# A change to a kernel

A Trainium2 kernel in raw Bass. Each change is traced through the code before it is run; then its result is given, and at the end why.

## The inputs

From the reference program:

~~~python
D_MODEL = 1024
BATCH = 1
SEQ = 512
DEPTH = 1
CHUNK = 64
A_HEADS = D_MODEL // 128
A_HEAD_DIM = 64
A_LEFT_CHUNKS = 8
A_BAND = A_LEFT_CHUNKS + 1
A_MAX_REL = 128
B_HEADS = D_MODEL // 128
B_Q_LORA = D_MODEL // 4
B_KV_LORA = D_MODEL // 8
B_NOPE = 64
B_ROPE = 32
B_V_DIM = 64
B_QK_DIM = B_NOPE + B_ROPE
ROPE_THETA = 10000.0
Q_BLOCK = 128
A_WIDTH = A_HEADS * A_HEAD_DIM
B_WIDTH = B_HEADS * B_V_DIM
D_MIX = A_WIDTH + B_WIDTH
IN_COLS = 3 * A_WIDTH + B_Q_LORA + B_KV_LORA + B_ROPE
D_FF = ((8 * D_MODEL // 3 + 127) // 128) * 128
EPS = 1e-6
NEG_INF = -1e30
CONV_WIDTH = D_MODEL // 2
RWKV_WIDTH = D_MODEL - CONV_WIDTH
RWKV_HEAD = 64
RWKV_HEADS = RWKV_WIDTH // RWKV_HEAD
CONV_K = 31
DECAY_LORA = 64
A_LORA = 64
GATE_LORA = 160
D_FF_2 = 2816
FFN_CONV_K = 3
N_RWKV_IN = 3 * RWKV_WIDTH + DECAY_LORA + A_LORA + GATE_LORA
N_IN = 2 * CONV_WIDTH + N_RWKV_IN
RMS_EPS = 1e-6
LN_EPS = 1e-5
LNX_EPS = 64e-5
_drawn_inputs = setup_inputs
def setup_inputs(seed=0):
    out = dict(first_inputs(seed))
    for name, value in second_inputs(seed + 1).items():
        if name != "x":
            out[name + "_2"] = value
    return out
def setup_inputs(seed=0):
    import zlib
    import numpy as np
    out = dict(_drawn_inputs(seed))
    spreads = {}
    factors = {'mix_norm': 4.59,
     'a_q_norm': 8.0,
     'a_k_norm': 8.0,
     'b_q_lat_norm': 8.0,
     'b_kv_lat_norm': 7.97,
     'b_q_nope_norm': 8.0,
     'b_q_rope_norm': 8.0,
     'b_k_nope_norm': 8.0,
     'b_k_rope_norm': 8.0,
     'ffn2_norm': 2.696,
     'mix_pre_g_2': 2.737,
     'mix_post_g_2': 3.769,
     'conv_dw_b_2': 7.093,
     'conv_ln_g_2': 15.96,
     'conv_ln_b_2': 37.096,
     'w2_2': 5.873,
     'k_k_2': 39.82,
     'k_a_2': 3.992,
     'lnx_g_2': 18.68,
     'lnx_b_2': 50.85,
     'ffn_pre_g_2': 2.869,
     'ffn_post_g_2': 4.144,
     'ffn_dw_b_2': 7.506}
    for name, (base, spread) in spreads.items():
        noise = np.random.default_rng([zlib.crc32(name.encode()), seed]).standard_normal(out[name].shape)
        drawn = base * np.exp(spread * noise) if base else spread * noise
        out[name] = __import__('jax').numpy.asarray(drawn.astype(out[name].dtype))
    for name, factor in factors.items():
        out[name] = (out[name] * factor).astype(out[name].dtype)
    return out
~~~

## The kernel

This version passes the check below. Parts that the changes do not touch are left out, as marked.

~~~python
from contextlib import ExitStack
import numpy as np
import concourse.bass as bass
from concourse import mybir
P = 128
T = 512
NT = T // P
D = 1024
KD = D // P
DFF = 2816
KF = DFF // P
CH = 64
NC = T // CH
RING = 4
SLAB = KD * P
DOWN_CUT = [(0, 8), (8, 16), (16, 22)]
CONV_K = 31
# ... lines 18 to 28 left out
    at, n = {}, 0
    for name, count in items:
        at[name] = n
# ... lines 32 to 41 left out
            ("ffn_dw_w", 3 * 2 * KF), ("ffn_dw_b", 2 * KF)]
VEC_AT, N_VEC = starts(VEC_COLS)
BOTH_COLS = [("ident", 128), ("head2", 2), ("ones", 1)]
BLOCK1_COLS = [("head4", 4), ("quarter", 1), ("swap", 128), ("maskq", 128), ("maskk", 64)]
BLOCK2_COLS = [("eye64", 64), ("su", 64), ("iu", 64), ("niu", 64), ("np0", 64), ("nq0", 64),
               ("off32", 64), ("off64", 64), ("center", 128), ("block", 128), ("mean512", 128), ("keep", 512)]
BOTH_AT, N_BOTH = starts(BOTH_COLS)
BLOCK1_AT, N_BLOCK1 = starts(BLOCK1_COLS)
BLOCK2_AT, N_BLOCK2 = starts(BLOCK2_COLS)
HI_AT = {"ffn1": 0, "mix": 1, "ffn2": 2, "mixpre": 3, "ffnpre": 4}
SCALED_AT = {"ffn1": 0, "mix": 1, "ffn2": 2, "mixpre": 3, "mixpost": 4, "ffnpre": 5, "ffnpost": 6}
# ... lines 53 to 60 stand in the diff
    for half, step in order:
        for g in range(2):
            for item in step.split():
                parts = item.split("+")
                unit += unit % 2 if len(parts) == 2 else 0
                made += 1
                for i, name in enumerate(parts):
                    plan[half, name, g] = (made, unit % 6, i, len(parts))
                unit += len(parts)
    return plan
RK_PLAN = recurrence_plan()
LORA = [(0, 0, 4), (0, 1, 5), (0, 2, 4), (1, 0, 5), (1, 1, 4), (1, 2, 5), (2, 2, 6), (3, 2, 7),
        (2, 0, 6), (3, 0, 7), (2, 1, 6), (3, 1, 7)]
LORA_AT = {(G, i): n + 1 for n, (G, i, _) in enumerate(LORA)}
IN1_RAW = ["cq0", "cq1", "ckv0", "kr0"] + [f"qa{j}" for j in range(4)] + [f"ka{j}" for j in range(4)]
LATENT_RAW = ["qn0", "qn1", "qn2", "qn3", "qr0", "qr1", "kn0", "kn1", "kn2", "kn3"]
def constants():
    p = np.arange(P)
    t = np.arange(CH)
    s = p[:, None] % CH
    c = {
        "ident": np.eye(P), "swap": np.eye(P)[:, (p // 32) * 32 + (p + 16) % 32],
        "head2": p[:, None] // 64 == np.arange(2), "head4": p[:, None] // 32 == np.arange(4),
        "ones": np.ones((P, 1)), "quarter": p[:, None] < 32,
        "eye64": s == t, "su": s < t, "iu": s <= t, "niu": -1.0 * (s <= t),
# ... lines 86 to 88 left out
        "keep": np.broadcast_to(np.arange(T) % CH != 0, (P, T)),
# ... lines 90 to 92 left out
        "maskq": np.broadcast_to(p[None, :] < CH, (P, P)),
        "maskk": np.full((P, CH), -1e30),
    }
    tables = [np.ascontiguousarray(np.concatenate([np.asarray(c[k]).astype(np.float32) for k, _ in cols], 1))
# ... lines 97 to 103 left out
def build(nc, x_in, slabs, ada_in, vec_in, both_in, block1_in, block2_in, rope_in, relb_in, lora_in, g2b_in,
          y_out):
    ctx = ExitStack()
    with ctx:
        base = -(-nc.sbuf_base // 64) * 64
        cursor = [base]
        def place(name, cols, dt=F32, offset=None):
            if offset is None:
# ... lines 112 to 114 left out
        def tiles(t, n, w=T):
# ... lines 116 to 121 left out
        vec_t, both_t = place("vec", N_VEC), place("both", N_BOTH)
# ... lines 123 to 134 left out
        def slot(name, at, n, dt=F32, w=T):
# ... lines 136 to 146 left out
        arena_t = place("in_arena", 2 * KF * T, offset=arena)
        in_arena = tiles(arena_t, 2 * KF)
        in_h = tiles(place("in_h", 2 * KD * T, offset=h_at), 2 * KD)
        conv_in, conv_out, conv_gate = tiles(arena_t, 4, T + 32), in_arena[:, 5:9, :], in_arena[:, 9:10, :]
        rk_r, rk_k, rk_v = (in_arena[:, 10 + 4 * i:14 + 4 * i, :] for i in range(3))
        rk_w, rk_a, rk_g, mP, mQ, mR, mO1, mO2, rk_b, lora, lora_act = (
            in_arena[:, 22 + 2 * i:24 + 2 * i, :] for i in range(11))
        tokV, tokK, mMT, mMR, tokB, mAR, tokQ, mX = (in_h[:, 2 * i:2 * i + 2, :] for i in range(8))
        mZ = rk_a
        gate = [rk_g[:, 0, :], rk_g[:, 1, :], conv_gate[:, 0, :], tmp[:, 4, :]]
        decay_at = ((conv_out[:, 0:2, :], conv_out[:, 2:4, :], mQ), (mMR, mAR, tokQ))
        key_at, prepare_at = (mP, mMT), (mQ, tokK)
        mG, mHD = mO1, mO2
        g2b, lora_act2 = g2b_t, tmp[:, 5, :]
        shift = tmp_t[:, 2 * T:2 * T + 2 * 516].rearrange("p (n w) -> p n w", n=2)
        def of_half(m, half):
            return m[:, 2 * half:2 * half + 2, :]
# ... lines 164 to 166 left out
        bank = [bank_pair[i // 2][:, T * (i % 2):T * (i % 2) + T] for i in range(8)]
        def vec(k, j=0, n=1):
            return vec_t[:, VEC_AT[k] + j:VEC_AT[k] + j + n]
        def const(k):
            for t, at, cols in ((both_t, BOTH_AT, BOTH_COLS), (block1_t, BLOCK1_AT, BLOCK1_COLS),
                                (block2_t, BLOCK2_AT, BLOCK2_COLS)):
                if k in at:
                    return t[:, at[k]:at[k] + dict(cols)[k]]
        ident = const("ident")
        mod = mod_t[:, 0:48]
        gs = {"mixpre": mod_t[:, 48:56], "ffnpre": mod_t[:, 56:64]}
        gp = {"mixpost": mod_t[:, 64:72], "ffnpost": mod_t[:, 72:80]}
        shf = {"mixpre": mod_t[:, 0:8], "ffnpre": mod_t[:, 24:32]}
        n_std, n_rs = small_t[:, 0:4], small_t[:, 4:8]
        both_ms, both_std, both_rs2, both_rs = (small_t[:, 8 + 4 * i:12 + 4 * i] for i in range(4))
        silc, mod_product = tmp_t[:, 2 * T:4 * T], tmp_t[:, 4 * T:6 * T]
        hd_rs = {"lat": small_t[:, 16:28], "main": small_t[:, 28:92], "up": small_t[:, 92:188]}
        gain_q = small_t[:, 200:203]
        row_max, row_nmax, row_sum = small_t[:, 188:192], small_t[:, 192:196], small_t[:, 196:200]
        d_end, omka = small_t[:, 216:232], small_t[:, 232:236]
        sems = {}
        def S(name):
# ... lines 189 to 199 stand in the diff
                return bank[b].rearrange("p (c t) -> p c t", c=NC)
            return bank_pair[b // 2][:, :].rearrange("p (c n t) -> p c n t", c=NC, n=2)[:, :, part, :]
        def spread_bank(r):
            return 7 if r >= 11 else 6 if r % 2 == 0 else 4
        def rows(m, g=slice(None)):
            return m[:, g, :].rearrange("p (c t) -> p c t", c=NC)
        def every_chunk(t64):
            return t64.unsqueeze(1).to_broadcast([P, NC, CH])
        block = ctx.enter_context(nc.Block())
        @block.sync
        def _(sp):
            for dst, src in ((both_t, both_in), (vec_t, vec_in)):
                sp.dma_start(dst[:, :], src).then_inc(S("tables_in"), 16)
# ... lines 213 to 226 left out
        def _(pool):
            def split(n, r, loads, first=False):
                pool.wait_ge(S(f"w_raw_in{r}"), loads)
                if not first:
# ... lines 231 to 235 left out
            for r in range(RING):
                split(r, r, 16, first=True)
# ... lines 238 to 241 left out
        def _(pe):
            mm = nc.tensor.matmul
            def passes(out, hi, lo, rhs_hi, rhs_lo, start, stop):
                mm(out, hi, rhs_hi, start=start, stop=False, skip_group_check=True)
                mm(out, hi, rhs_lo, start=False, stop=False, skip_group_check=True)
                return mm(out, lo, rhs_hi, start=False, stop=stop, skip_group_check=True)
            def product(out, n, r, act_h, act_l, ks=range(KD), first=0, start=True, stop=True, wait_k=None, at_slab=0):
                pe.wait_ge(S("w_split"), n + 1)
                for i, k in enumerate(ks):
                    if wait_k is not None:
# ... lines 252 to 255 left out
                    last = passes(out, hi, lo, act_h[:, first + k, :], act_l[:, first + k, :], a, b)
                return last
            def first_two(at, wait_k, wait_bank, late=None):
                for k in range(KD):
                    if late and k == 5:
                        norm_stats(late)
                    for n in range(2):
# ... lines 263 to 268 left out
                        last = passes(bank[n], w_hi[:, r, w], w_lo[:, r, w], h_hi[:, k, :], h_lo[:, k, :], k == 0, k == KD - 1)
                        if k == KD - 1:
                            last.then_inc(S("slab_done"), 1)
                if late:
                    norm_spread(late)
            def turned_passes(out, act_h, act_l, k, t, r, half, start, stop):
                tok, w = slice(P * t, P * t + P), slice(T * half, T * half + T)
                mm(out, act_h[:, k, tok], w_hi[:, r, w], start=start, stop=False, skip_group_check=True)
                mm(out, act_h[:, k, tok], w_lo[:, r, w], start=False, stop=False, skip_group_check=True)
                return mm(out, act_l[:, k, tok], w_hi[:, r, w], start=False, stop=stop, skip_group_check=True)
            def stat(out, square, mask, start, width):
                for t in range(NT):
                    last = mm(out[:, width * t:width * t + width], square[:, P * t:P * t + P], mask,
                              start=start and t == 0, stop=True, skip_group_check=True)
                return last
            def spread(out, cols, heads):
                w = P // heads
                for t in range(NT):
                    for e in range(heads):
                        c = cols[:, heads * t + e:heads * t + e + 1].to_broadcast([P, w])
                        if heads == 1:
                            last = nc.tensor.transpose(out[:, P * t:P * t + P], c, ident)
                        else:
                            last = mm(out[w * e:w * e + w, P * t:P * t + P], c, ident, start=True, stop=True,
                                      skip_group_check=True)
                return last
            def norm_stats(name):
                if name == "ffnpre":
                    for j in range(KD):
                        pe.wait_ge(S("pre_square"), j + 1)
                        stat(bank[7], tmp[:, j % 4, :], const("ones"), j == 0, 1).then_inc(S("pre_stat"), 1)
# ... lines 300 to 302 left out
                stat(bank[7], tmp[:, 4, :], const("ones"), True, 1).then_inc(S("norm_stat"), 1)
                pe.wait_ge(S("norm_square"), 8 * q + 8)
                stat(bank[7], tmp[:, 1, :], const("ones"), False, 1).then_inc(S("norm_stat"), 1)
            def gained_stats():
                pe.wait_ge(S("gained_acc"), 6)
                stat(bank[4], tmp[:, 5, :], const("ones"), True, 1).then_inc(S("gained_stat"), 1)
                pe.wait_ge(S("gained_square"), 8)
                stat(bank[4], tmp[:, 3, :], const("ones"), False, 1).then_inc(S("gained_stat"), 1)
# ... lines 311 to 317 left out
            def gate_up(name, o, norm):
                at = SLAB_AT[name]
                def pair(i, u):
# ... lines 321 to 325 left out
                pair(0, 1)
                with pe.Fori(1, KF // 2) as i:
                    pair(i, 0)
                    pair(i, 1)
            def down(name, o, done, done_at, norm):
                at = SLAB_AT[name]
                for m in range(KD):
# ... lines 333 to 338 left out
                    for s, (k0, k1) in enumerate(DOWN_CUT):
# ... lines 340 to 358 left out
            def head_stat(name, bk, col, mask, width, start):
# ... lines 360 to 362 left out
                stat(bank[bk][:, col:col + NT * width], tmp[:, raw_n[0] % 2, :], const(mask)[:, 0:width], start, width)\
# ... lines 364 to 378 left out
            for m in range(16):
# ... lines 380 to 385 left out
                elif m >= 12:
                    pe.wait_ge(S("w_split"), at + m + 1)
                    for k in (2 * (m - 12), 2 * (m - 12) + 1):
                        for t in range(NT):
                            if k == 0:
                                pe.wait_ge(S("in1_raw"), 9 + t)
                            last = turned_passes(bank[t], h_hi, h_lo, k, t, (at + m) % RING, k % 2, k == 0, k == KD - 1)
# ... lines 393 to 396 left out
                    last.then_inc(S("slab_done"), 1)
# ... lines 398 to 405 left out
            for t in range(14):
                if t < 6:
                    n = SLAB_AT["uq"] + t // 3
                    ks, first, a_hi, a_lo = range(2), 2 * (t % 3), cq_hi, cq_lo
                else:
                    n = SLAB_AT["ukv"]
                    ks, first, a_hi, a_lo = range(1), t - 6, ckv_hi, ckv_lo
# ... lines 413 to 420 left out
                for k in ks:
                    w = slice(P * (first + k), P * (first + k) + P)
                    if t < 10:
                        last = passes(bank[t % 4], w_hi[:, r, w], w_lo[:, r, w], a_hi[:, k, :], a_lo[:, k, :],
                                      k == 0, k == len(ks) - 1)
                    else:
                        last = turned_passes(bank[t % 4], a_hi, a_lo, 0, t - 10, r, 1, True, True)
                last.then_inc(S("slab_done" if t in (2, 5, 13) else "latent_mm"), 1)
# ... lines 429 to 439 left out
            def late_norm(j):
                if j < 10:
# ... lines 442 to 444 left out
                    head_spread(hd_rs["up"][:, at:at + NT * heads], heads)
# ... lines 446 to 450 left out
                mm(bank[7], const("swap"), m, start=True, stop=True).then_inc(S("swapped"), 1)
            def scores(s):
                h, q = divmod(s, NT)
                e, j, out = h % 2, (h % 8) // 2, bank[s % 3]
                L, e64 = P * (q + 1), slice(CH * e, CH * e + CH)
# ... lines 456 to 463 left out
                if h < 8:
                    mm(out[:, 0:L], qa[e64, j, qs], ka[e64, j, 0:L], start=True, stop=True).then_inc(S("scores"), 1)
                    return
                e32 = slice(32 * (h % 4), 32 * (h % 4) + 32)
                mm(out[:, 0:L], qn[e64, j, qs], kn[e64, j, 0:L], start=True, stop=False, skip_group_check=True)
                mm(out[:, 0:L], qr[e32, (h - 8) // 4, qs], kr[e32, 0, 0:L], start=False, stop=False,
                   skip_group_check=True, tile_position=(32 * (h % 4), 0))
                e1 = slice(32 * (h % 4), 32 * (h % 4) + 1)
                mm(out[:, L - CH:L], const("maskq")[e1, :], const("maskk")[e1, :], start=False, stop=True,
                   skip_group_check=True, tile_position=(32 * (h % 4), 0)).then_inc(S("scores"), 1)
            def turn(s):
# ... lines 475 to 477 left out
                for kt in range(s % NT + 1):
                    last = nc.tensor.transpose(bank[3 + s % 2][:, P * kt:P * kt + P], prob[:, s % 3, P * kt:P * kt + P], ident)
                last.then_inc(S("turned"), 1)
            def values(h):
                pe.wait_ge(S("probT"), NT * h + NT)
# ... lines 483 to 485 left out
                for kt in range(NT):
                    last = mm(bank[5 + (h // 2) % 2][CH * (h % 2):CH * (h % 2) + CH, P * kt:T],
                              v[:, kt, CH * (h % 8):CH * (h % 8) + CH], probT[:, NT * (h % 2) + kt, P * kt:T],
                              start=kt == 0, stop=kt == NT - 1, skip_group_check=True)
                last.then_inc(S("values"), 1)
            scores(0)
            for s in range(16 * NT + 2):
                if s + 1 < 16 * NT:
                    scores(s + 1)
                if s >= 2:
# ... lines 496 to 498 left out
                    if (s - 2) % NT == 0 and s > 2:
                        values((s - 2) // NT - 1)
# ... lines 501 to 508 left out
            pe.wait_ge(S("probT"), 16 * NT)
# ... lines 510 to 512 left out
            at = SLAB_AT["in2"]
            def project(m):
                if m >= 4:
                    pe.wait_ge(S("in2_raw"), m - 3 if m <= 18 else 16 + (m - 19) // 2)
                product(bank[m % 4], at + m, (at + m) % RING, h_hi, h_lo).then_inc(S("slab_done"), 1)
            last_use = {}
            def free_banks(name, g, half):
                _, b, _, parts = RK_PLAN[half, name, g]
                for bk in range(b, b + parts):
                    if bk in last_use:
                        before, value = last_use[bk]
# ... lines 524 to 549 stand in the diff
                for n in range(n0, n1):
                    G, i, b = LORA[n]
                    fs = slice(P * G, P * G + P)
                    if n == 0:
                        pe.wait_ge(S("lora_in"), 48)
                        pe.wait_ge(S("lora_act"), 3)
                    if n >= 2:
                        pe.wait_ge(S("lora_out"), n - 1)
                    out = bank[b]
                    if n == 0:
                        pe.wait_ge(S("x_final"), 8)
                    if i < 2:
                        r = slice(CH * i, CH * i + CH)
                        mm(out[:, :], lora[r, 0, fs], lora_act[r, 0, :], start=True, stop=True).then_inc(S("lora_mm"), 1)
                    else:
                        mm(out[:, :], lora[:, 1, fs], lora_act[:, 1, :], start=True, stop=False)
                        mm(out[:, :], g2b[0:32, fs], lora_act2[0:32, :], start=False, stop=True).then_inc(S("lora_mm"), 1)
            def key_norms(half):
                for g in range(2):
                    pe.wait_ge(S("rk_ksq"), 2 * half + g + 1)
                    if half:
                        pe.wait_ge(S("lora_out"), 10)
                    mm(bank[6 + g][:, :], const("block"), tmp[:, g, :], start=True, stop=True).then_inc(S("rk_kst"), 1)
            def bonus_sum(half, g):
                pe.wait_ge(S("rk_bz"), 2 * half + g + 1)
                if half == 0:
                    pe.wait_ge(S("lora_out"), 6)
                else:
                    pe.wait_ge(S("rk_out"), 2)
                mm(bank[4 + 2 * half + g], const("block"), mR[:, g, :], start=True, stop=True).then_inc(S("rk_bsum"), 1)
# ... lines 580 to 586 stand in the diff
                    made_plain("d", const("center"), mP, g, half)
                for g in range(2):
                    pe.wait_ge(S("rk_dsq"), 2 * half + g + 1)
                    pe.wait_ge(S("lora_out"), 12)
                    mm(bank[6 + g][:, :], const("block"), tmp[:, 2 + g, :], start=True, stop=True).then_inc(S("rk_dst"), 1)
            def recurrence(half):
                r_, k_, v_ = (of_half(m, half) for m in (rk_r, rk_k, rk_v))
# ... lines 594 to 635 stand in the diff
                    key_norms(1)
# ... lines 637 to 660 stand in the diff
                    pe.wait_ge(S("rk_kn"), 4)
                for c in range(1, NC - 1):
                    for g in range(2):
                        if c == 1:
                            ready("hd", g, half)
                            ready("g", g, half)
                            if half:
                                pe.wait_ge(S("conv_t"), 4)
                        else:
# ... lines 670 to 694 stand in the diff
                out = bank[b]
                mm(out[:, :], lhs, rhs[:, g, :], start=True, stop=True).then_inc(S("rk_mm"), 1)
            def conv_mean():
                pe.wait_ge(S("rk_bonus"), 4)
                for j in range(4):
                    pe.wait_ge(S("conv"), 4 * (CONV_K - 1) + j + 1)
                    last = mm(bank[6][:, :], const("mean512"), conv_out[:, j, :], start=j == 0, stop=j == 3)
                last.then_inc(S("conv_mean"), 1)
            def conv_stats():
                for j in range(4):
                    pe.wait_ge(S("conv_square"), j + 1)
                    stat(bank[7], tmp[:, j, :], const("ones"), j == 0, 1).then_inc(S("conv_stat"), 1)
# ... lines 707 to 730 left out
            for m in range(NT):
                product(bank[m], at + m, (at + m) % RING, h_hi, h_lo, ks=range(4), stop=False,
                        wait_k=(lambda k: pe.wait_ge(S("mix_split"), k + 1)) if m == 0 else None)
            for m in range(NT):
# ... lines 735 to 757 left out
        def _(act):
            f = nc.scalar.activation
            def norm_squares(name, src, wait=None):
                if name == "ffnpre":
                    for j in range(KD):
# ... lines 763 to 765 left out
                        f(tmp[:, j % 4, :], src[:, j, :], ACT.Square).then_inc(S("pre_square"), 1)
# ... lines 767 to 770 left out
                for j in range(KD):
                    if wait is not None:
# ... lines 773 to 777 left out
                    f(tmp[:, j % 2 if j else 4, :], src[:, j, :], ACT.Square).then_inc(S("norm_square"), 1)
                    if name == "mixpre":
                        if j >= 3:
                            act.wait_ge(S("gained_acc"), j - 2)
                        f(tmp[:, 2 + j % 2 if j else 5, :], src[:, j, :], ACT.Square, scale=vec("final_norm", j))\
# ... lines 783 to 791 left out
            def norm_hi(name, only=None):
                for j in range(KD) if only is None else (only,):
                    act.wait_ge(S("norm_t"), 8 * SCALED_AT[name] + j + 1)
                    if name in LATE:
                        f(h_hi[:, j, :], tmp[:, 2 + j % 2, :], ACT.Copy).then_inc(S("norm_hi"), 1)
                        continue
# ... lines 798 to 825 left out
            for i, name in enumerate(IN1_RAW + LATENT_RAW):
# ... lines 827 to 854 left out
            def softmax(s):
                h, q = divmod(s, NT)
                L = P * (q + 1)
# ... lines 858 to 862 left out
                src = prob[:, s % 3, 0:L] if h < 8 else bank[s % 3][:, 0:L]
                f(prob[:, s % 3, 0:L], src, ACT.Exp, bias=row_nmax[:, s % 4:s % 4 + 1],
                  accum_out=row_sum[:, s % 4:s % 4 + 1]).then_inc(S("probs"), 1)
            def keep_turned(s):
                h, q = divmod(s, NT)
# ... lines 868 to 870 left out
                n = NT * (h % 2)
# ... lines 872 to 876 left out
            for s in range(16 * NT + 2):
                if s < 16 * NT:
                    softmax(s)
                if s >= 2:
                    keep_turned(s - 2)
                    h, q = divmod(s - 2, NT)
                    if q == 3 and h < 6:
                        act.wait_ge(S("row_nmax"), NT * (h + 1))
# ... lines 885 to 906 left out
            def move(name, dst, g, half, scale=1.0):
                act.wait_ge(S("rk_mm"), RK_PLAN[half, name, g][0])
                f(rows(dst, g), made_at(half, name, g), ACT.Copy, scale=scale).then_inc(S("rk_" + name), 1)
            def inverse_root(first, eps, scale, ln, done):
                for g in range(2):
                    f(bank[6 + g][:, :], bank[6 + g][:, :], ACT.Ln, bias=eps, scale=scale).then_inc(S(ln), 1)
                for g in range(2):
                    act.wait_ge(S(ln), first + g + 1)
                    f(bank[6 + g][:, :], bank[6 + g][:, :], ACT.Exp, scale=-0.5).then_inc(S(done), 1)
            def lora_outs(n0, n1):
                for n in range(n0, n1):
                    G, i, b = LORA[n]
                    act.wait_ge(S("lora_mm"), n + 1)
                    if i < 2:
                        dst, bias = (rk_w, rk_a)[i][:, G % 2, :], vec(("w0", "a0")[i], G)
# ... lines 922 to 938 left out
            def recurrence(half):
                mW = of_half(rk_k, half)
                for g in range(2):
                    move("tk", tokK, g, half)
                    move("tb", tokB, g, half, scale=-1.0)
                    move("tq", tokQ, g, half)
                for g in range(2):
                    act.wait_ge(S("rk_mm"), RK_PLAN[half, "p1", g][0])
                    act.wait_ge(S("rk_r0"), 2 * half + g + 1)
                    move("q1", mQ, g, half)
                    move("p1", mP, g, half)
                for g in range(2):
                    move("x", mX, g, half)
                for g in range(2):
                    move("q2", mQ, g, half)
                for g in range(2):
                    act.wait_ge(S("rk_mm"), RK_PLAN[half, "q3", g][0])
                    move("q3", mQ, g, half)
# ... lines 957 to 959 left out
                for lvl in (1, 2):
                    for g in range(2):
                        act.wait_ge(S("rk_" + ("r3" if lvl == 1 else "r4")), 2 * half + g + 1)
                        move(f"rt{lvl}", mP, g, half)
                        move(f"y{lvl}", mQ, g, half)
                    if half == 0 and lvl == 1:
# ... lines 966 to 972 left out
                for g in range(2):
                    move("w", mW, g, half)
                    move("z", mZ, g, half)
# ... lines 976 to 979 left out
                for g in range(2):
                    move("y", mP, g, half)
            def values_turned(half):
                for g in range(2):
                    move("tv", tokV, g, half)
            def centred(half):
                for g in range(2):
                    move("d", mQ, g, half)
                    act.wait_ge(S("rk_d"), 2 * half + g + 1)
                    f(tmp[:, 2 + g, :], mQ[:, g, :], ACT.Square).then_inc(S("rk_dsq"), 1)
# ... lines 990 to 992 left out
            for m in range(15):
                raw_in(m)
                if m == 3:
                    act.wait_ge(S("in2_shifted"), 3)
                    f(lora_act[0:CH, 0, :], lora_act[0:CH, 0, :], ACT.Tanh).then_inc(S("lora_act"), 1)
# ... lines 998 to 1036 left out
        def _(dve):
# ... lines 1038 to 1105 left out
            def norm_add(name, src):
                norm_rs(name)
                for j in range(KD):
                    v.scalar_tensor_tensor(out=src[:, j, :], in0=src[:, j, :], scalar=gp[name][:, j:j + 1], in1=bank[6][:, :],
                                           op0=ALU.mult, op1=ALU.mult).then_inc(S("norm_t"), 1)
                    dve.wait_ge(S("norm_t"), 8 * SCALED_AT[name] + j + 1)
                    v.tensor_tensor(xT[:, j, :], xT[:, j, :], src[:, j, :], ALU.add).then_inc(S("norm_lo"), 1)
# ... lines 1113 to 1143 left out
            for name, n in (("ff_product", 2), ("act_lo", 2), ("taps", 4), ("up_product", 2)):
                for _ in range(n):
                    v.memset(small_t[:, 255:256], 0.0).then_inc(S(name), 1)
                    dve.wait_ge(S(name), _ + 1)
# ... lines 1148 to 1179 left out
            def split_latent(src, hi, lo):
                link(v.tensor_copy(hi, src))
                v.tensor_tensor(lo, src, hi, ALU.subtract).then_inc(S("cq_split"), 1)
            dest = [cq[:, 0, :], cq[:, 1, :], ckv[:, 0, :], kr[:, 0, :]] + [qa[:, j, :] for j in range(4)] + \
                   [ka[:, j, :] for j in range(4)] + [va[:, t, :] for t in range(NT)]
# ... lines 1185 to 1219 left out
            raw2 = [qn[:, j, :] for j in range(4)] + [qr[:, j, :] for j in range(2)] + [kn[:, j, :] for j in range(4)] + \
                   [vb[:, t, :] for t in range(NT)]
# ... lines 1222 to 1255 left out
            def score_max(s):
                h, q = divmod(s, NT)
# ... lines 1258 to 1273 left out
            def normalise(s):
                L, c = P * (s % NT + 1), s % 4
# ... lines 1276 to 1282 left out
            for s in range(16 * NT + 3):
                if s < 16 * NT:
                    score_max(s)
                if 1 <= s <= 16 * NT:
# ... lines 1287 to 1291 left out
                if s >= 3:
                    h, q = divmod(s - 3, NT)
# ... lines 1294 to 1325 left out
            def move(name, half, g, ins):
                dve.wait_ge(S("rk_mm"), RK_PLAN[half, name, g][0])
                ins(made_at(half, name, g)).then_inc(S("rk_" + name), 1)
            def masked(dst, src, mask, g):
                return v.tensor_tensor(rows(dst, g), src, every_chunk(const(mask)), ALU.mult)
            def shifted_half(half, i):
                shifted(3 + 6 * half + i, (rk_r, rk_k, rk_v)[i // 2][:, 2 * half + i % 2, :])
# ... lines 1333 to 1336 left out
            def prepare(half, g):
                G = 2 * half + g
                r_, k_, t = rk_r[:, G, :], rk_k[:, G, :], prepare_at[half][:, g, :]
                dve.wait_ge(S("lora_out"), LORA_AT[G, 0])
                link(v.tensor_tensor_scan(mO1[:, g, :], const("keep"), rk_w[:, g, :], 0.0, ALU.mult, ALU.add))
                v.tensor_tensor(mO2[:, g, :], mO1[:, g, :], rk_w[:, g, :], ALU.subtract).then_inc(S("rk_cum"), 1)
                dve.wait_ge(S("lora_out"), LORA_AT[G, 1])
                link(v.tensor_scalar(t, rk_a[:, g, :], vec("k_a", G), omka[:, G:G + 1], ALU.mult, ALU.add))
                link(v.tensor_tensor(k_, k_, t, ALU.mult))
                v.scalar_tensor_tensor(out=mR[:, g, :], in0=r_, scalar=vec("r_k", G), in1=k_,
# ... lines 1347 to 1354 left out
            def bonus(half, g):
                G = 2 * half + g
                dve.wait_ge(S("rk_bsum"), G + 1)
                v.tensor_tensor(rk_b[:, g, :], rk_v[:, G, :], bank[4 + 2 * half + g], ALU.mult).then_inc(S("rk_bonus"), 1)
            taps = [(k, j) for k in range(CONV_K) for j in range(4)]
            def convolve(n):
                for k, j in taps[:n]:
                    w, src = vec("conv_w", CONV_K * j + k), conv_in[:, j, 2 + k:2 + k + T]
                    if k == 0:
                        dve.wait_ge(S("in2_raw"), 15 + j + 1)
                        v.tensor_scalar(conv_out[:, j, :], src, w, vec("conv_b", j), ALU.mult, ALU.add).then_inc(S("conv"), 1)
                        continue
                    dve.wait_ge(S("conv"), 4 * (k - 1) + j + 1)
                    v.scalar_tensor_tensor(out=conv_out[:, j, :], in0=src, scalar=w, in1=conv_out[:, j, :],
                                           op0=ALU.mult, op1=ALU.add).then_inc(S("conv"), 1)
                del taps[:n]
            def factors(half):
                n0 = 2 * half
                r_, k_, kn_ = of_half(rk_r, half), of_half(rk_k, half), key_at[half]
                upto, inverse, before = decay_at[half]
                for g in range(2):
                    dve.wait_ge(S("rk_exp"), 3 * (n0 + g) + 3)
                    dve.wait_ge(S("rk_kn"), n0 + g + 1)
                    link(v.tensor_tensor(rk_a[:, g, :], rk_a[:, g, :], kn_[:, g, :], ALU.mult))
                    v.tensor_tensor(rk_a[:, g, :], rk_a[:, g, :], inverse[:, g, :], ALU.mult)
                    v.tensor_tensor(k_[:, g, :], k_[:, g, :], inverse[:, g, :], ALU.mult)
                    v.tensor_tensor(r_[:, g, :], r_[:, g, :], upto[:, g, :], ALU.mult)
                    v.tensor_copy(d_end[:, 8 * g:8 * g + 8], rows(upto, g)[:, :, CH - 1])
                    v.tensor_tensor(rk_w[:, g, :], kn_[:, g, :], before[:, g, :], ALU.mult).then_inc(S("rk_factors"), 1)
            def recurrence(half):
                n0 = 2 * half
                r_, mS = of_half(rk_r, half), of_half(rk_v, half)
                for g in range(2):
                    move("ar", half, g, lambda b: masked(mAR, b, "niu", g))
                    move("p0", half, g, lambda b: masked(mP, b, "np0", g))
                    dve.wait_ge(S("rk_p0"), n0 + g + 1)
                    v.tensor_tensor(rows(mR, g), rows(mP, g), every_chunk(const("eye64")), ALU.add).then_inc(S("rk_r0"), 1)
                    move("mr", half, g, lambda b: masked(mMR, b, "iu", g))
                    move("mt", half, g, lambda b: masked(mMT, b, "su", g))
                for g in range(2):
                    dve.wait_ge(S("rk_mm"), RK_PLAN[half, "q0", g][0])
                    b = made_at(half, "q0", g)
                    masked(mO1, b, "off32", g)
                    masked(mO2, b, "off64", g)
                    masked(mQ, b, "nq0", g).then_inc(S("rk_q0"), 1)
                convolve(10)
                def add_r(name, g, op=ALU.add):
                    move(name, half, g, lambda b: v.tensor_tensor(rows(mR, g), rows(mR, g), b, op))
                for g in range(2):
                    dve.wait_ge(S("rk_r0"), n0 + g + 1)
                    add_r("r1", g)
                    dve.wait_ge(S("rk_mm"), RK_PLAN[half, "q2", g][0])
                    move("p2", half, g, lambda b: v.tensor_copy(rows(mP, g), b))
                    convolve(4)
                for g in range(2):
                    dve.wait_ge(S("rk_r1"), n0 + g + 1)
                    add_r("r2", g)
                    if half == 0:
                        dve.wait_ge(S("rk_mm"), RK_PLAN[0, "x", 1][0])
                        keys(1, g)
                    convolve(5)
                for g in range(2):
                    dve.wait_ge(S("rk_r2"), n0 + g + 1)
                    add_r("r3", g)
# ... lines 1419 to 1421 left out
                for lvl in (1, 2):
                    for g in range(2):
                        dve.wait_ge(S("rk_r3" if lvl == 1 else "rk_r4"), n0 + g + 1)
                        add_r("r4" if lvl == 1 else "r5", g, ALU.subtract)
                        if half == 0:
                            convolve(8 if lvl == 1 else 5)
                    if half and lvl == 1:
# ... lines 1429 to 1438 left out
                for g in range(2):
                    move("g", half, g, lambda b: v.tensor_tensor(rows(mG, g), b, every_chunk(const("eye64")), ALU.add))
                    move("rho", half, g, lambda b: v.tensor_tensor(rows(r_, g), rows(r_, g), b, ALU.add))
                for g in range(2):
                    de = d_end[:, 8 * g:8 * g + 8].unsqueeze(2).to_broadcast([P, NC, CH])
                    move("hd", half, g, lambda b: v.tensor_tensor(rows(mHD, g), b, de, ALU.mult))
# ... lines 1445 to 1449 left out
                for c in range(1, NC - 1):
                    for g in range(2):
                        dve.wait_ge(S(f"rk_step{g}"), (NC - 2) * half + c)
                        dve.wait_ge(S("rk_hd"), n0 + g + 1)
                        v.scalar_tensor_tensor(out=mS[:, g, CH * (c + 1):CH * (c + 2)], in0=bank[6 + g][:, CH * c:CH * c + CH],
                                               scalar=d_end[:, 8 * g + c:8 * g + c + 1], in1=mHD[:, g, CH * c:CH * c + CH],
                                               op0=ALU.mult, op1=ALU.add).then_inc(S(f"rk_state{g}"), 1)
            def out(half):
                r_ = of_half(rk_r, half)
                for g in range(2):
                    G = 2 * half + g
# ... lines 1461 to 1465 left out
                    v.tensor_tensor(r_[:, g, :], mP[:, g, :], gate[G], ALU.mult).then_inc(S("rk_out"), 1)
# ... lines 1467 to 1497 left out
            def mix_split(j):
                src = conv_out[:, j, :] if j < 4 else rk_r[:, j - 4, :]
                link(v.tensor_copy(h_hi[:, j, :], src))
                v.tensor_tensor(h_lo[:, j, :], src, h_hi[:, j, :], ALU.subtract).then_inc(S("mix_split"), 1)
            recurrence(0)
            dve.wait_ge(S("rk_mm"), RK_PLAN[0, "y", 1][0])
# ... lines 1504 to 1510 left out
            dve.wait_ge(S("rk_mm"), RK_PLAN[1, "y", 1][0])
# ... lines 1512 to 1551 left out
def _layout(inp):
# ... lines 1553 to 1573 left out
    rw, zero = w2[:, 1024:], np.zeros((D, 96), np.float32)
# ... lines 1575 to 1577 left out
    for half in range(2):
# ... lines 1579 to 1589 left out
    pair = lambda v, n: _columns(np.tile(v, n), 1)
# ... lines 1591 to 1611 left out
    both, block1, block2, rope = constants()
# ... lines 1613 to 1630 left out
~~~

## The check

Each version is built for the chip and then run in the instruction-level simulator with its race detector on. The run must end, and the outputs must be finite and agree with the reference within bounds. A version can fail by a data race, a semaphore race, a deadlock, NaN or inf, wrong values, a read of memory that it has not written, or a refusal by the build. The simulator fills memory that was never written with NaN and refuses most reads of bytes that still belong to an earlier tile.

## Change 1, to the kernel above

~~~diff
--- before.py
+++ after.py
@@ -53,8 +53,8 @@
 NORMS = ["ffn1", "mix", "ffn2", "mixpre", "mixpost", "ffnpre", "ffnpost"]
 LATE = ["ffn1", "mix", "ffn2"]
 SUMMED = [n for n in NORMS if n != "ffnpre"]
-RK_STEPS = ["tv", "tk tb tq", "ar+p0 mr+mt", "q0", "q1 p1", "x", "p2+r1", "q2", "r2 q3", "r3", "rt1 y1", "r4",
-            "rt2 y2", "r5", "w+z", "g+rho", "hd", "y", "d"]
+RK_STEPS = ["tv", "tk tb tq", "ar+p0", "mr+mt", "q0", "q1 p1", "x", "p2+r1", "q2", "r2 q3", "r3", "rt1", "y1", "r4",
+            "rt2", "y2", "r5", "w+z", "g+rho", "hd", "y", "d"]
 def recurrence_plan():
     plan, made, unit = {}, 0, 0
     order = [(0, step) for step in RK_STEPS[:-1]] + [(1, RK_STEPS[0]), (0, RK_STEPS[-1])] + [(1, step) for step in RK_STEPS[1:]]
@@ -189,11 +189,17 @@
             if name not in sems:
                 sems[name] = ctx.enter_context(nc.semaphore(name))
             return sems[name]
-        def chunk(m, e, g, c):
-            return m[CH * e:CH * e + CH, g, CH * c:CH * c + CH]
-        def two_chunks(m, first, apart, e, g, c):
-            both = m[CH * e:CH * e + CH, first:first + 2 * apart, :].rearrange("p (n d) w -> p n d w", n=2)
-            return both[:, :, g, CH * c:CH * c + CH]
+        def by_feature(e, c):
+            return e, c
+        def by_token(e, c):
+            return c % 2, 2 * (c // 2) + e
+        def block_of(m, lies, e, g, c):
+            p, n = lies(e, c)
+            return m[CH * p:CH * p + CH, g, CH * n:CH * n + CH]
+        def two_blocks(m, first, apart, lies, e, g, c):
+            p, n = lies(e, c)
+            both = m[CH * p:CH * p + CH, first:first + 2 * apart, :].rearrange("p (n d) w -> p n d w", n=2)
+            return both[:, :, g, CH * n:CH * n + CH]
         def made_at(half, name, g):
             _, b, part, parts = RK_PLAN[half, name, g]
             if parts == 1:
@@ -524,26 +530,31 @@
                         pe.wait_ge(S("rk_" + before), value)
                     last_use[bk] = (name, 2 * half + g + 1)
                 return b, parts
-            def made_in(pairs, name, g, half):
+            def turned_over(m, name, g, half):
                 b, _ = free_banks(name, g, half)
-                for i, (lhs, rhs) in enumerate(pairs):
-                    for c in range(NC):
-                        for e in range(2):
-                            if rhs is None and e == 0:
-                                last = nc.tensor.transpose(bank[b][0:CH, CH * c:CH * c + CH], chunk(lhs, 0, g, c), ident[0:CH, 0:CH])
-                                continue
-                            r = const("eye64")[CH * e:CH * e + CH, :] if rhs is None else chunk(rhs, e, g, c)
-                            last = mm(bank[b][CH * e:CH * e + CH, CH * c:CH * c + CH], chunk(lhs, e, g, c), r,
-                                      start=i == 0 and c == 0, stop=i == len(pairs) - 1, skip_group_check=True)
-                return last.then_inc(S("rk_mm"), 1)
-            def made_two(lhs, m, first, apart, name, g, half):
-                b, _ = free_banks(name, g, half)
-                for c in range(NC):
-                    for e in range(2):
-                        out = bank[b + c // 4][CH * e:CH * e + CH, P * (c % 4):P * (c % 4) + P]
-                        last = mm(out.rearrange("p (n t) -> p n t", n=2), chunk(lhs, e, g, c),
-                                  two_chunks(m, first, apart, e, g, c), start=c % 4 == 0, stop=True, skip_group_check=True)
-                return last.then_inc(S("rk_mm"), 1)
+                for j in range(NT):
+                    last = nc.tensor.transpose(bank[b][:, P * j:P * j + P], m[:, g, P * j:P * j + P], ident)
+                last.then_inc(S("rk_mm"), 1)
+            def made(pairs, operands, result, name, g, half, across=None):
+                b, parts = free_banks(name, g, half) if across != 1 else RK_PLAN[half, name, g][1::2]
+                if across is None:
+                    blocks = [(e, 2 * j + h) for j in range(NT) for e in range(2) for h in range(2)]
+                else:
+                    blocks = [(c % 2 ^ across, c) for c in range(NC)]
+                for e, c in blocks:
+                    p, n = result(e, c)
+                    if parts == 2:
+                        out = bank[b + n // 4][CH * p:CH * p + CH, P * (n % 4):P * (n % 4) + P].rearrange("p (n t) -> p n t", n=2)
+                        opens = across != 1 and c // 2 in (0, 2) and (across == 0 or e == 0)
+                    else:
+                        out = bank[b][CH * p:CH * p + CH, CH * n:CH * n + CH]
+                        opens = across != 1 and c // 2 == 0 and (across == 0 or e == 0)
+                    for i, (lhs, rhs) in enumerate(pairs):
+                        r = two_blocks(*rhs, operands, e, g, c) if parts == 2 else block_of(rhs, operands, e, g, c)
+                        last = mm(out, block_of(lhs, operands, e, g, c), r, start=opens and i == 0,
+                                  stop=i == len(pairs) - 1, skip_group_check=True)
+                if across != 0:
+                    last.then_inc(S("rk_mm"), 1)
             def ready(name, g, half):
                 pe.wait_ge(S("rk_" + name), 2 * half + g + 1)
             def lora_products(n0, n1):
@@ -580,7 +591,7 @@
             def values_turned(half):
                 for g in range(2):
                     pe.wait_ge(S("in2_shifted"), 9 + 6 * half)
-                    made_in([(of_half(rk_v, half), None)], "tv", g, half)
+                    turned_over(of_half(rk_v, half), "tv", g, half)
             def finish(half):
                 for g in range(2):
                     ready("y", g, half)
@@ -594,42 +605,42 @@
                 mW, mS = k_, v_
                 for g in range(2):
                     ready("factors", g, half)
-                    made_in([(k_, None)], "tk", g, half)
-                    made_in([(rk_a, None)], "tb", g, half)
-                    made_in([(rk_w, None)], "tq", g, half)
+                    turned_over(k_, "tk", g, half)
+                    turned_over(rk_a, "tb", g, half)
+                    turned_over(rk_w, "tq", g, half)
                 if half:
                     bonus_sum(1, 0)
                     bonus_sum(1, 1)
-                for g in range(2):
-                    made_two(rk_a, in_arena, 10 + 2 * half, 12 - 2 * half, "p0", g, half)
-                    made_two(k_, in_arena, 10 + 2 * half, 12 - 2 * half, "mt", g, half)
-                for g in range(2):
-                    made_in([(rk_w, rk_a)], "q0", g, half)
+                rw = (in_arena, 10 + 2 * half, 12 - 2 * half)
+                for name, pair in (("p0", (rk_a, rw)), ("mt", (k_, rw)), ("q0", (rk_w, rk_a))):
+                    for across in range(2):
+                        for g in range(2):
+                            made([pair], by_feature, by_token, name, g, half, across)
                 for g in range(2):
                     ready("p0", g, half)
                     ready("q0", g, half)
-                    made_in([(mP, mQ)], "q1", g, half)
-                    made_in([(mQ, mP)], "p1", g, half)
+                    made([(mP, mQ)], by_token, by_token, "q1", g, half)
+                    made([(mQ, mP)], by_token, by_token, "p1", g, half)
                 for g in range(2):
                     ready("mt", g, half)
-                    made_in([(mMT, tokV)], "x", g, half)
+                    made([(mMT, tokV)], by_token, by_token, "x", g, half)
                 for g in range(2):
                     ready("r0", g, half)
                     ready("q1", g, half)
                     ready("p1", g, half)
-                    made_two(mQ, in_arena, 28, 4, "r1", g, half)
-                for g in range(2):
-                    made_in([(mP, mQ)], "q2", g, half)
+                    made([(mQ, (in_arena, 28, 4))], by_token, by_token, "r1", g, half)
+                for g in range(2):
+                    made([(mP, mQ)], by_token, by_token, "q2", g, half)
                 for g in range(2):
                     ready("r1", g, half)
                     ready("q2", g, half)
                     ready("p2", g, half)
-                    made_in([(mQ, mR)], "r2", g, half)
-                    made_in([(mP, mQ)], "q3", g, half)
+                    made([(mQ, mR)], by_token, by_token, "r2", g, half)
+                    made([(mP, mQ)], by_token, by_token, "q3", g, half)
                 for g in range(2):
                     ready("r2", g, half)
                     ready("q3", g, half)
-                    made_in([(mQ, mR)], "r3", g, half)
+                    made([(mQ, mR)], by_token, by_token, "r3", g, half)
                 if half == 0:
                     pe.wait_ge(S("rk_kn"), 2)
                     lora_products(6, 10)
@@ -637,24 +648,34 @@
                 for lvl, off in ((1, mO1), (2, mO2)):
                     for g in range(2):
                         ready("r3" if lvl == 1 else "r4", g, half)
-                        made_in([(mR, None)], f"rt{lvl}", g, half)
-                        made_in([(off, mR)], f"y{lvl}", g, half)
-                    for g in range(2):
-                        ready(f"rt{lvl}", g, half)
-                        ready(f"y{lvl}", g, half)
-                        made_in([(mP, mQ)], "r4" if lvl == 1 else "r5", g, half)
+                        turned_over(mR, f"rt{lvl}", g, half)
+                    for across in range(2):
+                        for g in range(2):
+                            made([(off, mR)], by_token, by_feature, f"y{lvl}", g, half, across)
+                    for across in range(2):
+                        for g in range(2):
+                            if across == 0:
+                                ready(f"rt{lvl}", g, half)
+                                ready(f"y{lvl}", g, half)
+                            made([(mP, mQ)], by_feature, by_token, "r4" if lvl == 1 else "r5", g, half, across)
                     if half:
                         (conv_mean if lvl == 1 else conv_stats)()
                 for g in range(2):
                     ready("r5", g, half)
                     ready("tq", g, half)
                     ready("x", g, half)
-                    made_two(mR, in_h, 12, 2, "z", g, half)
-                for g in range(2):
-                    ready("z", g, half)
-                    made_two(mW, in_h, 8, 2, "rho", g, half)
-                for g in range(2):
-                    made_in([(tokK, tokV), (tokB, mZ)], "hd", g, half)
+                    made([(mR, (in_h, 12, 2))], by_token, by_token, "z", g, half)
+                for across in range(2):
+                    for g in range(2):
+                        if across == 0:
+                            ready("z", g, half)
+                        made([(mW, (in_h, 8, 2))], by_token, by_feature, "rho", g, half, across)
+                for across in range(2):
+                    for g in range(2):
+                        made([(tokK, tokV), (tokB, mZ)], by_token, by_feature, "hd", g, half, across)
+                for across in range(2):
+                    for g in range(2):
+                        made_y(g, half, across)
                 if half:
                     conv_spread()
                 else:
@@ -670,25 +691,29 @@
                             pe.wait_ge(S(f"rk_state{g}"), (NC - 2) * half + c - 1)
                         src = mHD if c == 1 else mS
                         for e in range(2):
-                            last = mm(bank[6 + g][CH * e:CH * e + CH, CH * c:CH * c + CH], chunk(mG, e, g, c),
-                                      chunk(src, e, g, 0 if c == 1 else c), start=True, stop=True, skip_group_check=True)
+                            last = mm(bank[6 + g][CH * e:CH * e + CH, CH * c:CH * c + CH], block_of(mG, by_feature, e, g, c),
+                                      block_of(src, by_feature, e, g, 0 if c == 1 else c), start=True, stop=True, skip_group_check=True)
                         last.then_inc(S(f"rk_step{g}"), 1)
                 for g in range(2):
                     pe.wait_ge(S(f"rk_state{g}"), (NC - 2) * (half + 1))
                     ready("rho", g, half)
-                    made_y(g, half, r_, mS)
-            def made_y(g, half, r_, mS):
-                b, _ = free_banks("y", g, half)
-                out = bank[b]
+                    end_y(g, half, r_, mS)
+            def made_y(g, half, across):
+                b = free_banks("y", g, half)[0] if across == 0 else RK_PLAN[half, "y", g][1]
                 for c in range(NC):
+                    e = c % 2 ^ across
+                    o = bank[b][CH * e:CH * e + CH, CH * c:CH * c + CH]
+                    mm(o, block_of(tokV, by_token, e, g, c), block_of(mMR, by_token, e, g, c),
+                       start=across == 0 and c < 2, stop=False, skip_group_check=True)
+                    mm(o, block_of(mZ, by_token, e, g, c), block_of(mAR, by_token, e, g, c), start=False, stop=c == 0,
+                       skip_group_check=True)
+            def end_y(g, half, r_, mS):
+                b = RK_PLAN[half, "y", g][1]
+                for c in range(1, NC):
                     for e in range(2):
-                        o = out[CH * e:CH * e + CH, CH * c:CH * c + CH]
-                        mm(o, chunk(tokV, e, g, c), chunk(mMR, e, g, c), start=c == 0, stop=False, skip_group_check=True)
-                        if c:
-                            s = mHD if c == 1 else mS
-                            mm(o, chunk(s, e, g, 0 if c == 1 else c), chunk(r_, e, g, c), start=False, stop=False,
-                               skip_group_check=True)
-                        last = mm(o, chunk(mZ, e, g, c), chunk(mAR, e, g, c), start=False, stop=True, skip_group_check=True)
+                        s = mHD if c == 1 else mS
+                        last = mm(bank[b][CH * e:CH * e + CH, CH * c:CH * c + CH], block_of(s, by_feature, e, g, 0 if c == 1 else c),
+                                  block_of(r_, by_feature, e, g, c), start=False, stop=True, skip_group_check=True)
                 last.then_inc(S("rk_mm"), 1)
             def made_plain(name, lhs, rhs, g, half):
                 b, _ = free_banks(name, g, half)
~~~

### Trace

1. The diff, in order.
- `RK_STEPS`: `ar+p0` and `mr+mt` become two steps, as do `rt1`/`y1` and `rt2`/`y2`. This changes `rk_mm` counts and banks 0-5.
- `by_feature`, `by_token`, `block_of`, `two_blocks`: new block addressing in 64-partition halves.
- `turned_over`, `made`: replace `made_in`/`made_two`. They write banks 0-5 and increment `rk_mm`.
- `values_turned`, `tk/tb/tq`: full 128x128 transposes.
- `p0, mt, q0`: new calls on rk_a, k_, rk_w and `rw`; then `q1` through `r3`: new calls on mP, mQ, mR, mMT, tokV.
- Levels 1 and 2, `z`, `rho`, `hd`: new layouts, and `across` passes for `y1`, `y2`, `r4`, `r5`, `rho` and `hd`.
- `made_y` before the state scan, `end_y` after it: tokV, mMR, mZ, mAR, then states and `r_`.
- Scan: `chunk` becomes `block_of(..., by_feature, ...)`.

2. Does a transpose land where `by_token` says? Input columns `P*j:P*j+P` hold chunks 2j and 2j+1, and the rows hold feature halves e=0,1. The output has partition half c%2 and column block 2j+e. `return c % 2, 2 * (c // 2) + e` is the same. Turning mR over (`rt1`) takes block (h, 2j+e) to partition e, column 2j+h=c, which is `by_feature`. The `r4` call reads mP as `by_feature`, so it matches. Nothing accumulates in these banks, so each transpose clearing bits does no harm.

3. Do operands agree in layout?
- `q0`: rk_w and rk_a by feature, result by token. mO1, mO2 and mQ inherit that.
- `x`: mMT and tokV, both by token.
- `y1`: off and mR by token, result by feature.
- `r4`: mP and mQ by feature, result by token, subtracted from mR by token.
- `z`: mR with `(in_h, 12, 2)`, which is tokQ at 12 and mX at 14, by token.
- `rho`: mW with `(in_h, 8, 2)`, which is tokB and mAR. G and rho come out by feature, where `r_` and the scan need them.
- `hd`: result by feature, so the `d_end` scaling per feature row holds.
The masks depend on p%64 and t only (`s = p[:, None] % CH`), so they serve either layout. `(in_arena, 28, 4)` picks mP at 28 and mR at 32. For half 1, `12, 10` picks r at 12 and rk_w at 22, ending at 32 of 44 tiles.

4. Plan by hand, half 0 (bank; count):
- tv 0,1 (1,2). g0's tk,tb,tq 2,3,4; g1's 5,0,1 (3-8).
- p0 g0 2-3, g1 4-5 (9,10). mt g0 0-1, g1 2-3 (11,12). q0 4,5 (13,14).
- q1,p1 0,1 / 2,3 (15-18). x 4,5. r1 0-1 / 2-3. q2 4,5. r2,q3 0,1 / 2,3. r3 4,5 (29,30).
- rt1 0,1 (31,32). y1 2,3 (33,34). r4 4,5 (35,36). rt2 0,1. y2 2,3. r5 4,5 (41,42).
- z 0-1 / 2-3 (43,44). rho 4-5 / 0-1. hd 2,3. y 4,5 (49,50).
The queue increments in that order. p0 adds on `across == 1`, g0 then g1; mt and q0 likewise. Both `rt1` come before both `y1`. The y increment sits in `end_y`, after hd. The consumers take values from `RK_PLAN`.

5. Can splitting into `across` passes deadlock? `mt` pass 0, g1 needs banks 2-3, hence `rk_p0`>=1. DVE gives that after count 9, before it waits on mr. `q0` g0 needs `rk_p0`>=2, and DVE reaches p0 g1 only after mr and mt of g0 at count 11; all mt passes precede q0 on PE. For `r4`, pass 0 g1 waits on rt1 g1. ACT moves that after y1 g0 (33), already issued. For y, banks 4,5 were last used by rho g0; `free_banks` waits `rk_rho`>=1, whose producer needs count 45 only. Both values are issued before `made_y`. In half 1, p0 is 4-5 / 0-1, mt is 2-3 / 4-5, q0 is 0,1, rho is 0-1 / 2-3, hd is 4,5, y is 0,1. The waits have the same form, and none waits forward.

6. Paired banks: the recorded name is the PE one. For `p2+r1` that is `r1`, yet DVE evacuates r1 before p2. Could r2 overwrite p2's source? `ready("p2", g, half)` precedes r2 in the same banks, 0,1 for g0 and 2,3 for g1. For mt, z and rho, the recorded name is the one evacuated last. Closed.

7. Accumulation bits. The Trainium skill's PSUM page says a first matmul clears its 2 KiB bank on the quadrants it writes, and that a non-first write overwrites where bits are clear. With `across` None, opens occur at e=0, c=0,1 (also 4,5 for pairs), the first write of each partition half in each bank. With pass 0, c=0,1 (and 4,5) open halves 0 and 1; there e=c%2 and n=c. Pass 1 never opens. For p0 it writes n=2(c//2)+1-c%2: p=0 had even n before and gets odd n now. Those bits are clear, so it overwrites. For `hd`, the second pair of each block adds to the first. `RK_PLAN[...][1::2]` yields (bank, parts), so pass 1 uses the right bank.

8. The split y group. `made_y` opens at c=0,e=0 and c=1,e=1 in pass 0. The second matmul, mZ with mAR, adds. `end_y` covers c=1..7 for both e with `start=False`, adding onto set bits. c=0 needs no state term. Does anything clear bank 4/5 (half 0) or 0/1 (half 1) meanwhile? The scan writes `bank[6 + g]`. The remaining lora products 10 and 11 name banks 6 and 7. `tv` of half 1 comes after the recurrence in the plan and takes 0,1. The spread target of `conv_spread` is left out; the `conv_t` wait before the scan's first write suggests 6/7, and nothing printed puts it in bank 0 or 1.

9. Who wrote the operands `made_y` now reads earlier? mZ: `ready("z", g, half)` is met in the rho loop. mAR and mMR are written by DVE before r5, and `ready("r5")` covers them because that queue is in order. tokV is moved by ACT before x, and `ready("x")` covers it. `r_`, which rho modifies, is read only in `end_y` after `ready("rho")`. The states are waited for by `rk_state`. mHD chunk 0 is covered by `ready("hd")`. Writers of these buffers for half 1 wait on y or later, so reading earlier opens no overwrite.

10. In-place writes. ACT rewrites mP[g] and mQ[g] for rt2/y2 only after `rk_r4`, itself after the r4 count of that g, signalled by the last matmul of pass 1. mO1 as mG is rewritten after rho's count, past y1. mO2 as mHD is rewritten after hd's count, past y2. The p1 and q2 waits stay on plan values.

11. Row tile against column tile. Crossed blocks have lhs and rhs in one 64-half and output in the other, so row tile 64 with column tile 0 occurs. The skill's TensorE page says rows come from the operands' start and columns from the output's, and that both tilings compose. So it is legal. The PSUM page warns that different row tiles writing one bank and quadrant together collide. Pass 0 uses row c%2 into half c%2; pass 1 uses the other row. Between them stand the eight or more blocks of the other g in other banks, and matmuls complete in program order. Across-None calls and `end_y` keep row equal to column.

12. Weighing. No fault was met. Layouts, counts, banks and bits all agree. The riskiest new access is the y bank left open across the scan; it closes on `bank[6 + g]` for the scan and `start=False` in `end_y`, with the unprinted `conv_spread` the residual doubt. Second is the crossed row tile, closed by the g loop inside `for across in range(2)`. The forecast is that this version ends and matches the reference.

Verdict before the run: it passes the check (chance of passing: 88 in 100).

### Result

The version failed with a data race.

~~~text
PsumBankConflict: PSUM bank conflict (core 0): PE WRITE(banks1) and the earlier PE WRITE(banks1) both use PSUM bank 2, partitions 0-31, and nothing orders them: the earlier instruction is PE instruction #5078 and engine PE is only synchronized with PE instructions through #5067. PSUM collision: two Tensor Engine matmuls from different row tiles (stationary operands at SBUF partitions 0 and 64, tiling mode 64x64) write the same PSUM bank quadrant (partitions 0-63 and 0-63) without ordering. The PE array runs different row tiles of one tiling mode concurrently; on trn2 this is NRT error 1004 (PSUM_COLLISION) at 4 or more fp32 columns per matmul and silently wrong sums at 1-2 columns.
Prior Instruction I-4210 :  PE Matmult out=[dt.float32@banks1_set+256:[[1024, 64], [1, 128]]] in=[dt.float32@in_arena_83_set+5248:[[22528, 64], [6144, 2], [1, 64]], dt.float32@in_arena_83_set+12416:[[22528, 64], [1, 64]]] start_tensor_calc=False stop_tensor_calc=True tile_size=(64, 64) tile_position=(0, 0) 
Current Instruction I-4226 :  PE Matmult out=[dt.float32@banks1_set+128:[[1024, 64], [1, 128]]] in=[dt.float32@in_arena_83_set+1446912:[[22528, 64], [6144, 2], [1, 64]], dt.float32@in_arena_83_set+1454080:[[22528, 64], [1, 64]]] start_tensor_calc=False stop_tensor_calc=True tile_size=(64, 64) tile_position=(64, 0) 
~~~

## Trying a fix

Step 11 found the crossed row tiles but ruled them safe because matmuls complete in program order. The message shows that this does not order two row tiles. The earlier write, at `banks1` +256 with row tile 0, is `p0` g0 pass 0, c=2. The current one, at +128 with row tile 64, is pass 1, c=0, e=1. Both hit bank 2, partitions 0-63.

~~~diff
--- before.py
+++ after.py
@@ -531,4 +531,8 @@
                     last_use[bk] = (name, 2 * half + g + 1)
                 return b, parts
+            crossed = {}
+            def end_pass(last, name, g, half):
+                crossed[name, g, half] = len(crossed) + 1
+                last.then_inc(S("rk_crossed"), 1)
             def turned_over(m, name, g, half):
                 b, _ = free_banks(name, g, half)
@@ -538,4 +542,6 @@
             def made(pairs, operands, result, name, g, half, across=None):
                 b, parts = free_banks(name, g, half) if across != 1 else RK_PLAN[half, name, g][1::2]
+                if across == 1:
+                    pe.wait_ge(S("rk_crossed"), crossed[name, g, half])
                 if across is None:
                     blocks = [(e, 2 * j + h) for j in range(NT) for e in range(2) for h in range(2)]
@@ -556,4 +562,6 @@
                 if across != 0:
                     last.then_inc(S("rk_mm"), 1)
+                else:
+                    end_pass(last, name, g, half)
             def ready(name, g, half):
                 pe.wait_ge(S("rk_" + name), 2 * half + g + 1)
@@ -701,4 +709,6 @@
             def made_y(g, half, across):
                 b = free_banks("y", g, half)[0] if across == 0 else RK_PLAN[half, "y", g][1]
+                if across == 1:
+                    pe.wait_ge(S("rk_crossed"), crossed["y", g, half])
                 for c in range(NC):
                     e = c % 2 ^ across
@@ -706,6 +716,8 @@
                     mm(o, block_of(tokV, by_token, e, g, c), block_of(mMR, by_token, e, g, c),
                        start=across == 0 and c < 2, stop=False, skip_group_check=True)
-                    mm(o, block_of(mZ, by_token, e, g, c), block_of(mAR, by_token, e, g, c), start=False, stop=c == 0,
-                       skip_group_check=True)
+                    last = mm(o, block_of(mZ, by_token, e, g, c), block_of(mAR, by_token, e, g, c), start=False, stop=c == 0,
+                              skip_group_check=True)
+                if across == 0:
+                    end_pass(last, "y", g, half)
             def end_y(g, half, r_, mS):
                 b = RK_PLAN[half, "y", g][1]
~~~

Every pass 1, `made_y` included, now waits for the last matmul of its own pass 0. That increment is already issued, so no wait points forward, and `rk_mm` counts stay. The uncounted g1 increment follows the g0 one in PE order. `end_y` returns to the other row tile after the `rk_state` waits, whose DVE producers waited for `rk_step` past `made_y`. The risks are one more semaphore and a hidden value fault. Chance of passing: 85 in 100.

The patched version passed the check.

The run confirms that a completion wait between the two passes clears the race and that no other fault that the check finds hid behind it; the patched version was not run on a chip. The patch cures the fault, since the wait on `rk_crossed` is a real order. It gives up any overlap of a pass 1 with the end of its own pass 0. The `made_y` hunks were not tested alone. `end_y` needs no wait of its own, as the `rk_state` waits already reach past `made_y`.

## Why change 1 failed

The deciding rule is in the message and on the PSUM page of the Trainium skill: different row tiles of one tiling mode may not write one bank and quadrant at once, and software must order them. Before the change, `made_in` and `made_two` read both operands from half `e` and wrote half `e`, so each half had one row tile per product, and `free_banks` ordered successive products.

Overlapping writes of this kind do harm a chip (error 1004 at 4 or more columns; these have 128). Whether this pair, with 13 block matmuls between them, would overlap on a chip was not tried.

The trace in hindsight. Step 11 went wrong. It found the exact hazard, then closed it with "Between them stand the eight or more blocks of the other g in other banks, and matmuls complete in program order." Distance in the queue was taken for ordering, although the PSUM page it cites puts the synchronization between row tiles on software. The cue was printed: `made` calls `free_banks` only `if across != 1`, `made_y` only `if across == 0`, and no wait on a pass 0 matmul of `p0` stands before its pass 1; the `free_banks` waits of g=1 are for evacuations of earlier products. Step 12 then counted the g loop as the closing line. For this pair the gap is c=3 to 7 of g=0 plus eight of g=1.

The same gap stood in the `mt`, `q0`, `y1`, `y2`, `r4`, `r5`, `rho`, `hd` and `y` calls with `across`. The bank plan, layouts and accumulation flags recount as the trace has them, and the patched version keeps them.

To carry over. When writes to one PSUM bank and quadrant come from different row tiles of one tiling mode of TensorE, look for a semaphore wait, direct or through another engine, or an explicit drain, that reaches past the first tile's write before the second tile writes. Other matmuls in between do not count as that wait or drain.
